# A change to a kernel

A Trainium2 kernel in Tile. Each change is traced through the code before it is run; then its result is given, and at the end why.

## The inputs

From the reference program:

~~~python
D_MODEL = 1024
BATCH = 1
SEQ = 256
DEPTH = 2
HEAD_DIM = 64
N_Q_HEADS = 8
N_KV_HEADS = 2
GQA_GROUP = N_Q_HEADS // N_KV_HEADS
ATTN_WIDTH = N_Q_HEADS * HEAD_DIM
KV_WIDTH = N_KV_HEADS * HEAD_DIM
QKV_COLS = ATTN_WIDTH + 2 * KV_WIDTH
CONV_WIDTH = D_MODEL - ATTN_WIDTH
IN_COLS = QKV_COLS + 3 * CONV_WIDTH
D_FF = 2752
BLOCK = 128
WINDOW = 128
N_BUCKETS = 32
MAX_DISTANCE = 128
GRID_W = 64
ROPE_THETA = 10000.0
SHORT_K = 3
HYENA_EMB = 33
HYENA_FILTER_WIDTH = 64
HYENA_MIN_DECAY = math.log(1e-2) / 0.3
HYENA_MAX_DECAY = math.log(1e-2) / 1.5
EPS = 1e-6
NEG_INF = -1e30
N_EVEN = (DEPTH + 1) // 2
N_ODD = DEPTH // 2
DA_HEADS = 4
DA_HEAD_DIM = 64
DA_WIDTH = DA_HEADS * 2 * DA_HEAD_DIM
CONV_CH = 512
CONV_WIDTH_2 = 31
SB_HEADS = 8
SB_HEAD_DIM = 64
SB_WIDTH = SB_HEADS * SB_HEAD_DIM
N_BRANCH = 3
Q_BLOCK = 128
MAX_POS_OFFSET = 1024
NEG_INF_2 = -1e30
IN_SIZES = (DA_WIDTH, DA_WIDTH, DA_WIDTH, 2 * CONV_CH, SB_WIDTH, SB_WIDTH, SB_WIDTH, N_BRANCH * D_MODEL)
def setup_inputs(seed=0):
    out = dict(first_inputs(seed))
    for name, value in second_inputs(seed + 1).items():
        if name != "x":
            out[name + "_2"] = value
    return out
def setup_inputs(seed=0):
    import zlib
    import numpy as np
    out = dict(_drawn_inputs(seed))
    spreads = {}
    factors = {'a_qk_g': 8.0,
     'a_sink': 8.0,
     'b_conv_b': 5.237,
     'c_qk_g': 8.0,
     'd_conv_b': 2.849,
     'd_f_b1': 3.05,
     'd_f_b2': 3.098,
     'd_f_b3': 3.26,
     'd_f_freq': 4.104,
     'norm_mix_g_2': 6.403,
     'qn_g_2': 8.0,
     'kn_g_2': 8.0,
     'lam_q1_2': 5.177,
     'lam_k1_2': 7.996,
     'lam_q2_2': 4.604,
     'lam_k2_2': 8.0,
     'subln_g_2': 6.625,
     'b_dw_2': 5.596,
     'conv_ln_g_2': 8.0,
     'conv_ln_b_2': 8.0,
     'b_proj_b_2': 6.734}
    for name, (base, spread) in spreads.items():
        noise = np.random.default_rng([zlib.crc32(name.encode()), seed]).standard_normal(out[name].shape)
        drawn = base * np.exp(spread * noise) if base else spread * noise
        out[name] = __import__('jax').numpy.asarray(drawn.astype(out[name].dtype))
    for name, factor in factors.items():
        out[name] = (out[name] * factor).astype(out[name].dtype)
    return out
~~~

## The kernel

This version passes the check below. Parts that the changes do not touch are left out, as marked.

~~~python
import itertools
import math
from contextlib import ExitStack, contextmanager
import numpy as np
import concourse.bass as bass
import concourse.tile as tile
from concourse import mybir
F32 = mybir.dt.float32
F32R = mybir.dt.float32r
BF = mybir.dt.bfloat16
I32 = mybir.dt.int32
AF = mybir.ActivationFunctionType
ALU = mybir.AluOpType
AX = mybir.AxisListType
PSUM = bass.MemoryType.PSUM
DRAM = bass.MemoryType.DRAM
P = 128
S = 256
D = 1024
EPS = 1e-6
NEG = -1e30
NRAW = 4
NHL = 3
OFF = 2000
OFFN = 5000
OFFT = 3000
# ... lines 27 to 32 stand in the diff
    c = {}
    c["c_ident"] = np.eye(P, dtype=f)
    i = np.arange(P)
    c["c_trig"] = np.stack([
        np.where(i[None, :] < i[:, None], f(0), f(NEG)),
        np.where(i[None, :] > i[:, None], f(NEG), f(0)),
        (i[:, None] < i[None, :]).astype(f),
    ], axis=1).astype(f)
    rel = np.arange(511) - 255
    n = np.abs(rel)
    edges = [8, 12, 16, 23, 32, 46, 64, 91]
    b = np.where(n < 8, n, 7 + sum((n >= e).astype(int) for e in edges))
    b = b + np.where(rel > 0, 16, 0)
    oh = np.zeros((32, 512), f)
    ok = n <= 128
    oh[b[ok], np.arange(511)[ok]] = 1.0
    c["c_t5"] = oh
    mk = np.zeros((1, 512), f)
    mk[0, :511][~ok] = NEG
    c["c_t5m"] = mk
    inv = 10000.0 ** (-np.arange(0, 32, 2, dtype=np.float64) / 32)
    t = np.arange(S)
    ang = np.concatenate([(t // 64)[:, None] * inv, (t % 64)[:, None] * inv], axis=1)
    c["c_ax"] = np.stack([np.cos(ang), np.sin(ang)], axis=1).astype(f)
    c["c_inv"] = (10000.0 ** (-np.arange(0, 64, 2, dtype=np.float64) / 64)).astype(f)[None]
    L = S
    tl = np.linspace(0.0, 1.0, L)[:, None]
    w = (2.0 * math.pi / L) * np.arange(L)[:, None]
    fr = np.linspace(1e-4, 15, 16)[None, :]
    c["c_hz"] = np.ascontiguousarray(
        np.concatenate([tl, np.cos(fr * w), -np.sin(fr * w)], axis=1).T).astype(f)
    deltas = np.abs(np.linspace(math.log(1e-2) / 0.3, math.log(1e-2) / 1.5, 512))
    dec = np.exp(-tl * deltas).astype(f)
    dec1 = dec.copy()
    dec1[0] = 0.0
    c["c_hd"] = np.stack([dec, dec1], axis=1)
# ... lines 69 to 74 left out
class Net:
    def __init__(self, tc, es, I, out):
        self.tc, self.nc, self.I, self.out = tc, tc.nc, I, out
        e = es.enter_context
        self.const = e(tc.tile_pool(name="const", bufs=1))
        self.wp = e(tc.tile_pool(name="wp", bufs=1))
        self.pp = e(tc.tile_pool(name="pp", bufs=1))
# ... lines 82 to 85 left out
        self.ph, self.bufs, self.late = None, {}, None
        self.yq, self.yn, self.ht, self.pc = {}, {}, {}, {}
        self.nrm, self.next = None, None
# ... lines 89 to 111 left out
    def t(self, tag, shape, dt=F32, name=None):
        name = name or tag
        if tag in self.side[1]:
            return self.side[0].tile(shape, dt, name=name, tag=tag, bufs=self.side[1][tag])
        if isinstance(self.bufs[tag], str):
            tag = self.bufs[tag]
        return self.ph.tile(shape, dt, name=name, tag=tag, bufs=self.bufs[tag])
    def raw(self, shape):
        return self.wp.tile(shape, F32, name="raw", tag="raw", bufs=NRAW)
    def whl(self, tag, shape, dt=F32R):
        return self.wp.tile(shape, dt, name=tag, tag=tag, bufs=NHL)
    def row4(self, tag, shape, dt=F32):
        return self.pp.tile(shape, dt, name=tag, tag=tag, bufs={"hh": 4, "y": 2, "gt": 1, "macc": 1}[tag])
    def sm(self, shape, dt=F32, name="sm"):
        return self.pp.tile(shape, dt, name=name, tag="sm", bufs=28)
    def vt(self, shape, name):
        return self.pp.tile(shape, F32, name=name, tag="v", bufs=2)
# ... lines 129 to 131 left out
        return self.pp.tile(shape, F32, name=name, tag="ns", bufs=8)
# ... lines 133 to 136 left out
    def fill(self):
        while self.fillers:
            try:
                next(self.fillers[0])
# ... lines 141 to 143 left out
    def pump(self):
# ... lines 145 to 147 left out
        if self.bg is not None:
            next(self.bg, None)
# ... lines 150 to 156 left out
    def wsplit(self, raw, shape, rows=P, tag=None):
# ... lines 158 to 161 left out
        with self.tc.high_priority(offset=OFF), ExitStack() as es:
# ... lines 163 to 165 left out
            self.split_into(raw, hi[:rows], lo[:rows], self.nc.gpsimd if self.fresh > 0 else None)
# ... lines 167 to 173 left out
    def rsqrt(self, v, tiles=None):
        nc = self.nc
        sh = list(v.shape)
        h, a, b = tiles or [self.sm(sh, name="rs") for _ in range(3)]
        hi = h.bitcast(I32)
        nc.vector.tensor_single_scalar(hi, v.bitcast(I32), 1, op=ALU.logical_shift_right)
# ... lines 180 to 197 left out
    def mod_unit(self, key, c):
        nc = self.nc
        cond, w, bias, kinds = self.mods[key]
        first = key == "a0" and c < 2
        cs = slice(c * D, c * D + D)
        wv = w.rearrange("(p k) n -> p k n", k=8)
        acc = self.row4("gt" if first and c == 0 else "macc", [P, D])
        def mac(raw, k):
            if k == 0:
                nc.vector.tensor_scalar(acc, raw, cond[:, 0:1], None, op0=ALU.mult)
            else:
                nc.vector.scalar_tensor_tensor(acc, raw, cond[:, k:k + 1], acc, op0=ALU.mult, op1=ALU.add)
        for k in range(8):
            late = "mraw" in self.bufs
            raw = self.t("mraw", [P, D]) if late else self.raw([P, D])
            nc.sync.dma_start(raw, wv[:, k, cs])
            self.flush()
            if late:
                self.late = lambda raw=raw, k=k: mac(raw, k)
            else:
                mac(raw, k)
# ... lines 219 to 223 left out
        if first:
# ... lines 225 to 261 left out
        nc, I = self.nc, self.I
# ... lines 263 to 280 left out
            for j in range(3):
                nc.sync.dma_start(cw[:, j, :].rearrange("p (q c) -> p q c", c=4),
                                  w[j:j + 1, :].rearrange("o (q p c) -> (o p) q c", p=P, c=4))
            cb = self.param(("cb", key), [P, nq * 4])
            nc.sync.dma_start(cb.rearrange("p (q c) -> p q c", c=4),
                              bias.rearrange("o (q p c) -> (o p) q c", p=P, c=4))
        yield
        for l in range(2):
            gb = self.param(("gb", l), [P, 2, 64])
            nc.sync.dma_start(gb[:, 0, :], I["qn_g_2"][l:l + 1].to_broadcast([P, 64]))
            nc.sync.dma_start(gb[:, 1, :], I["kn_g_2"][l:l + 1].to_broadcast([P, 64]))
            li = 0.8 - 0.6 * math.exp(-0.3 * l)
            gsub = self.param(("gsub", l), [P, 1], I["subln_g_2"][l:l + 1].rearrange("o p -> p o"))
            nc.vector.tensor_scalar(gsub, gsub, float(1.0 - li), None, op0=ALU.mult)
            cols = self.param(("cols", l), [P, 3, 4])
            for i, n in enumerate(("b_dw_2", "conv_ln_g_2", "conv_ln_b_2")):
                nc.sync.dma_start(cols[:, i, :], I[n][l:l + 1].rearrange("o (p c) -> (o p) c", c=4))
            self.param(("br", l), [P, 64], I["b_router_2"][l:l + 1].to_broadcast([P, 64]))
            v = self.t("s1", [P, 4, 64], name="lamv")
            for i, n in enumerate(("lam_q1_2", "lam_k1_2", "lam_q2_2", "lam_k2_2")):
                nc.sync.dma_start(v[:, i, :], I[n][l:l + 1].to_broadcast([P, 64]))
            s = self.sm([P, 2], name="lams")
            for i in range(2):
                nc.vector.tensor_tensor(v[:, 2 * i, :], v[:, 2 * i, :], v[:, 2 * i + 1, :], op=ALU.mult)
            nc.vector.tensor_reduce(s, v[:, 0::2, :], axis=AX.X, op=ALU.add)
            nc.scalar.activation(s, s, AF.Exp)
            o = self.param(("lam", l), [P, 1])
            nc.vector.scalar_tensor_tensor(o, s[:, 0:1], float(li), s[:, 1:2], op0=ALU.add, op1=ALU.subtract)
            yield
    def scale_shift(self, key, c):
        self.ensure(key, c + 1)
        sh, sc = self.mcol[key, c], self.mcol[key, c + 1]
        gs, gg = self.pp.tile([P, 8], F32, name="gs", tag="gs", bufs=2), self.pc["g", key, c]
        self.nc.vector.scalar_tensor_tensor(gs, sc, 1.0, gg, op0=ALU.add, op1=ALU.mult)
        return gs, sh
    def gate_row(self, src):
# ... lines 317 to 325 stand in the diff
        self.sq = nc.scalar.activation(y[:, cs], self.x[t][:, cs], AF.Square, accum_out=q[:, c:c + 1])
        if c == 0:
            nc.vector.tensor_scalar(q[:, 2:3], q[:, 0:1], 1.0 / D, EPS, op0=ALU.mult, op1=ALU.add)
    def norm_rows(self, t):
        nc = self.nc
        y, q = self.yq[t]
        with self.tc.high_priority(offset=OFFN + OFFT * t):
            v = q[:, 3:4]
            nc.vector.scalar_tensor_tensor(v, q[:, 1:2], 1.0 / D, q[:, 2:3], op0=ALU.mult, op1=ALU.add)
            s = self.ns([P, 2], "rn")
            h, a = s[:, 0:1], s[:, 1:2]
            nc.vector.tensor_single_scalar(h.bitcast(I32), v.bitcast(I32), 1, op=ALU.logical_shift_right)
            nc.vector.tensor_scalar(h.bitcast(I32), h.bitcast(I32), -1.0, float(0x5F3759DF), op0=ALU.mult, op1=ALU.add)
            for c in (3.0, 12.0, 768.0):
                nc.vector.scalar_tensor_tensor(a, h, v, h, op0=ALU.mult, op1=ALU.mult)
                nc.vector.scalar_tensor_tensor(h, a, c, h, op0=ALU.subtract, op1=ALU.mult)
            nc.vector.tensor_scalar(y[:, :P], self.ident, h, -1.0 / 8192, op0=ALU.mult, op1=ALU.mult)
        self.yn[t] = y, h
    def normed(self, t):
        if t not in self.yn:
            self.norm_rows(t)
        return self.yn[t]
    def modulated(self, t):
        if t in self.ht:
            return self.ht.pop(t)
        nc = self.nc
        y, _ = self.normed(t)
        (gs, sh), split = self.nrm
        v = self.vt([P, 8, P], "v")
        if split:
            a = self.row4("hh", [P, 8, P], F32R)
            b = self.row4("hh", [P, 8, P], F32R)
        with self.tc.high_priority(offset=OFFN):
            for g in range(2):
                pt = self.psum4("bg")
                for j in range(4):
                    nc.tensor.matmul(pt[:, j, :], self.x[t][:, g * 4 + j::8], y[:, :P], start=(j == 0), stop=(j == 3),
                                     skip_group_check=True)
                for j in range(4):
                    k = g * 4 + j
                    if j % 2:
                        nc.scalar.activation(v[:, k, :], pt[:, j, :], AF.Identity, scale=gs[:, k:k + 1], bias=sh[:, k:k + 1])
                    else:
                        nc.vector.tensor_scalar(v[:, k, :], pt[:, j, :], gs[:, k:k + 1], sh[:, k:k + 1],
# ... lines 370 to 374 left out
    def ahead_norm(self, t):
        if self.nrm is None:
            self.nrm = self.scale_shift(*self.next[0]), self.next[1]
        self.ht[t] = self.modulated(t)
# ... lines 379 to 387 left out
    def load4(self, wv, q, c0, N):
        raw = self.raw([P, 4, N])
        self.nc.sync.dma_start(raw, wv[:, q * 4:q * 4 + 4, c0:c0 + N])
        return raw
    def gemm(self, H, wv, K, c0, N, acc, first=True, last=True):
        nc = self.nc
        for q in range(K // 4):
            raw = self.ahead.pop(0) if self.ahead else self.load4(wv, q, c0, N)
            for h in range(2):
                w = self.wsplit(raw[:, 2 * h:2 * h + 2, :], [P, 2, N])
                for t in range(2):
                    for j in range(2):
                        k = q * 4 + h * 2 + j
                        self.mm3(acc[t][:, :N], H(k, t), (w[0][:, j, :], w[1][:, j, :]),
                                 first and k == 0, last and k == K - 1)
# ... lines 403 to 407 left out
    def resid(self, t, c, acc, gate, mul):
# ... lines 409 to 411 left out
        with self.tc.high_priority(offset=OFFN + OFFT * t):
            nc.vector.scalar_tensor_tensor(tmp, acc, mul, gate[:, cs], op0=ALU.mult, op1=ALU.mult)
            nc.vector.tensor_tensor(self.x[t][:, cs], self.x[t][:, cs], tmp, op=ALU.add)
            self.ssq_half(t, c)
    def last_gemm(self, units, gate, extra, mul=1.0):
# ... lines 417 to 420 left out
        for i, (mk, a) in enumerate(units):
# ... lines 422 to 425 left out
            if i < n - NHL - extra:
# ... lines 427 to 431 left out
        for t in range(2):
            for c in range(2):
                for i, w, a in tail:
                    self.mm3(acc[t][c], a(t), w(c), i == 0, i == n - 1)
                self.resid(t, c, acc[t][c], gate, mul)
            if t == 0:
                self.wait = self.sq
            self.ahead_norm(t)
    def k_units(self, w, H, sizes, tag, extra):
# ... lines 441 to 443 left out
        def mk(i):
            def f():
                q, j = divmod(i, 2)
                if j == 0:
                    raw = hold[q] = self.raw([P, 2, D])
                    w(raw, q)
# ... lines 450 to 476 left out
    def ffn(self, w1, w3, w2, norm, gate_fn, first):
        nc = self.nc
        bufs = dict(b4=3, s1=7, s2=4) if first else dict(mraw=6)
        with self.phase(G=24, sl=4, rt2=2, **bufs):
            H = self.begin(*norm)
            if first:
                self.more_mods()
                self.bg = self.setup()
            w1v = w1.rearrange("(p k) n -> p k n", k=8)
            w3v = w3.rearrange("(p k) n -> p k n", k=8)
            G = {}
            for n in range(6):
                if n < 5:
# ... lines 490 to 492 left out
                    N = 512
                else:
                    acc = [self.psum("mm") for _ in range(2)]
                    for q in range(2):
                        raw = self.raw([P, 4, 2, 192])
                        for m, wv in enumerate((w1v, w3v)):
                            nc.sync.dma_start(raw[:, :, m, :], wv[:, q * 4:q * 4 + 4, 2560:2752])
                        for h in range(2):
                            w = self.wsplit(raw[:, 2 * h:2 * h + 2], [P, 2, 2, 192])
# ... lines 502 to 507 left out
                    N = 192
# ... lines 509 to 511 left out
            if first:
                for _ in self.bg:
                    pass
                self.bg = None
            gate = gate_fn()
            def load(raw, q):
                if q < 10:
                    nc.sync.dma_start(raw, w2[q * 256:q * 256 + 256].rearrange("(k p) n -> p k n", p=P))
                else:
                    nc.sync.dma_start(raw[:, 0, :], w2[2560:2688])
                    nc.sync.dma_start(raw[:64, 1, :], w2[2688:2752])
            sizes = [P] * 21 + [64]
            XT = XTRA["ffn0" if first else "ffn"]
# ... lines 525 to 528 left out
            self.last_gemm(self.k_units(load, HG, sizes, *XT), gate, XT[1], 0.5)
# ... lines 530 to 552 left out
    def qkT(self, Q, K, gcol):
# ... lines 554 to 558 left out
        for t in range(2):
# ... lines 560 to 567 left out
            for g in range(2):
                gs = slice(g * 64, g * 64 + 64)
                if gcol is not None:
                    nc.vector.tensor_scalar(kz[g][gs, ts], pk[gs, :P], gcol[gs, 1:2], None, op0=ALU.mult)
                else:
                    nc.vector.tensor_copy(kz[g][gs, ts], pk[gs, :P])
# ... lines 574 to 624 left out
    def padded(self, src, pl, pr):
        nc = self.nc
        o = self.t("pad", [P, 4, pl + S + pr])
        nc.gpsimd.memset(o[:, :, 0:pl], 0.0)
        if pr:
            nc.gpsimd.memset(o[:, :, pl + S:pl + S + pr], 0.0)
# ... lines 631 to 653 left out
    def out_proj(self, w, parts, gate, xt):
        nc = self.nc
        wa = [w[0:512].rearrange("(k p) n -> p k n", p=P), w[512:1024].rearrange("(p k) n -> p k n", k=4)]
        def load(raw, q):
            i = 1 - q // 2
            nc.sync.dma_start(raw, wa[i][:, (q % 2) * 2:(q % 2) * 2 + 2, :])
# ... lines 660 to 662 left out
        self.last_gemm(self.k_units(load, H, [P] * 8, *xt), gate, xt[1])
    def t5_bias(self, table):
        nc, I = self.nc, self.I
# ... lines 666 to 692 left out
    def mixer_ab(self, w_in, w_out, norm, gate_fn):
        nc, I = self.nc, self.I
        with self.phase(G=6, b4=6, mraw=2, kz=2, e2=4, pad=1, B4=3, rt2=2):
            gcol, sink, cw, cb = (self.pc[k] for k in (("gcol",), ("sink",), ("cw", "ab"), ("cb", "ab")))
            H = self.begin(*norm)
# ... lines 698 to 728 left out
        nc, I = self.nc, self.I
# ... lines 730 to 807 left out
    def mixer_cd(self, w_in, w_out, norm, gate_fn):
        nc, I = self.nc, self.I
        with self.phase(G=4, b4=5, kz=2, e2=6, pad=2, B4=6, rt2="e2", w1=3, tab=1):
            ax = self.t("w1", [P, 2, 2, 32], name="ax")
# ... lines 812 to 820 left out
            H = self.begin(*norm)
# ... lines 822 to 824 left out
            for t in range(2):
                r = self.t("b4", [P, 640], name="rope")
                for i, (h0, nh) in enumerate(((0, 8), (8, 2))):
                    xv = T[t][:, h0 * 64:(h0 + nh) * 64].rearrange("p (h d e) -> p h d e", d=32, e=2)
                    rv = r[:, h0 * 64:(h0 + nh) * 64].rearrange("p (h e d) -> p h e d", d=32, e=2)
                    for e, op in ((0, ALU.subtract), (1, ALU.add)):
                        tmp = self.t("w1", [P, 8, 32], name="rtmp")
# ... lines 832 to 873 left out
            for c in range(4):
# ... lines 875 to 881 left out
                y = self.t("w1", [P, S], name="yc")
# ... lines 883 to 887 left out
    def setup2(self):
        nc, I = self.nc, self.I
# ... lines 890 to 898 left out
        pi = self.sm([P, 2], I32, name="posi")
# ... lines 900 to 912 left out
        nc.vector.tensor_single_scalar(a.bitcast(I32), r.bitcast(I32), 0x7FFFFFFF, op=ALU.bitwise_and)
# ... lines 914 to 921 left out
        nc, I = self.nc, self.I
# ... lines 923 to 972 left out
        nc, I = self.nc, self.I
# ... lines 974 to 1034 left out
        nc, I = self.nc, self.I
# ... lines 1036 to 1053 left out
    def dwconv(self, u, cw, cols):
        nc = self.nc
        o = self.t("B4", [P, 4, S], name="dw")
# ... lines 1057 to 1159 left out
    def mixer2(self, l, norm, gate_fn):
        nc, I = self.nc, self.I
        with self.phase(G=5, mraw=2, b4=6, b2=5, rt2="b2"):
            es = self.open_side(B4=2, pad=1, b3=1, e2=4, cw=1, tap=1)
            H = self.begin(*norm)
# ... lines 1165 to 1175 left out
            self.ring = self.open_side(ring=3)
# ... lines 1177 to 1184 left out
            mh = [self.row4("hh", [P, 8, P], F32R) for _ in range(4)]
            bb = self.row4("gt", [P, D])
            nc.sync.dma_start(bb, I["b_proj_b_2"][l:l + 1].to_broadcast([P, D]))
            pr = {0: (ya, I["w_proj_a_2"][l].rearrange("(k p) n -> p k n", p=P)),
                  1: (yb, I["w_proj_b_2"][l].rearrange("(p k) n -> p k n", k=4)),
                  2: (yc, I["w_proj_c_2"][l].rearrange("(k p) n -> p k n", p=P))}
            for n, i in enumerate((0, 2, 1)):
                G = gates(i)
                (h, lo), w = pr[i]
# ... lines 1194 to 1212 left out
            gate = gate_fn()
            w = I["w_out_2"][l].rearrange("(k p) n -> p k n", p=P)
            def load(raw, q):
                nc.sync.dma_start(raw, w[:, 2 * q:2 * q + 2, :])
            xt = XTRA["mix2"]
            self.last_gemm(self.k_units(load, lambda k, t: (mh[2 * t][:, k, :], mh[2 * t + 1][:, k, :]), [P] * 8, *xt), gate, xt[1])
    def route(self, hT, l):
        nc, I = self.nc, self.I
# ... lines 1221 to 1261 left out
        pp = self.psum("bg")
# ... lines 1263 to 1268 left out
        pos1, posm = r2("pos1"), r2("posm")
        nc.vector.scalar_tensor_tensor(pos1, pp[:, :P].rearrange("p (t e) -> p t e", t=2), 1.0, sel,
                                       op0=ALU.add, op1=ALU.mult)
        nc.vector.tensor_scalar(posm, pos1, -1.0, None, op0=ALU.add)
        cnt = self.t("r", [P, 65], name="cnt")
        nc.vector.tensor_copy(cnt[:, :64], pp[:, 128:192])
        nc.vector.tensor_copy(cnt[:64, 64:65], pp[:64, 192:193])
        return tuple([a[:, t, :] for t in range(2)] for a in (pos1, posm, wt)) + (cnt,)
    def overflow_list(self, pos1, w, cnt):
# ... lines 1278 to 1281 left out
        for dst, t_, src in ((ovb, tmp, cnt[:32, :64]), (ovc[:, 0:1], ovc[:, 1:2], cnt[:64, 64:65])):
# ... lines 1283 to 1291 left out
        oq = self.t("w1", [32, 2, 64], name="oq")
# ... lines 1293 to 1299 left out
        ohT = self.t("w1", [64, 2, 32], name="ohT")
        nc.vector.tensor_copy(ohT, pt[:64, 0:2, :32])
        pt = self.psum4("bg")
        for t in range(2):
            nc.tensor.transpose(pt[:64, t, :], pos1[t], self.ident)
            nc.tensor.transpose(pt[:64, 2 + t, :], w[t], self.ident)
        pw = self.t("yy", [64, 4, P], name="pw")
        nc.vector.tensor_copy(pw, pt[:64])
        ps = self.psum("bg")
        first = True
        for t in range(2):
            nc.tensor.matmul(ps[:, t * 32:t * 32 + 32], pw[:, t, :], ohT[:, 0, :], start=first, stop=False,
                             skip_group_check=True)
            first = False
# ... lines 1314 to 1319 left out
        pov = self.t("r", [P, 2, 36], name="pov")
        wov = self.t("r", [P, 2, 36], name="wov")
        nc.vector.memset(pov, -1.0)
        nc.vector.memset(wov, 0.0)
        nc.vector.tensor_scalar(pov[:, :, :32], ps[:, 0:64].rearrange("p (t j) -> p t j", t=2), -1.0, None, op0=ALU.add)
        nc.vector.tensor_copy(wov[:, :, :32], ps[:, 64:128].rearrange("p (t j) -> p t j", t=2))
        el = self.t("r", [1, 40], I32, name="el")
        nc.vector.memset(el, 0)
        nc.vector.tensor_copy(el[:, :33], ps[0:1, 128:161])
        return pov, wov, el
    def swiglu_rows(self, ps):
        nc = self.nc
        sl = self.t("w1", [P, S], name="sl2")
        g = self.t("w1", [P, S], name="g2")
        nc.scalar.activation(sl, ps[:, :S], AF.Silu)
        nc.vector.tensor_tensor(g, ps[:, S:], sl, op=ALU.mult)
        return g
    def pair_in(self, xd, c0, W):
        nc = self.nc
        ps = self.psum("bg")
        for m in range(2):
            for k in range(8):
                for e in range(2):
                    nc.tensor.matmul(ps[e * 64:e * 64 + 64, m * S:m * S + S], xd(k, c0 + e * 64), W[e][m](k),
                                     start=(m == 0 and k == 0), stop=(k == 7), skip_group_check=True)
        return ps
    def pair_out(self, ps, W, Dw, cw, gate):
        nc = self.nc
        g = self.swiglu_rows(ps)
        pt = self.psum4("tr")
        for k in range(2):
            nc.tensor.transpose(pt[:, k, :], g[:, k::2], self.ident)
        for t in range(2):
            nc.tensor.transpose(pt[:, 2 + t, :], Dw[t][:, cw:cw + P], self.ident)
        gT = self.t("w1", [P, 2, P], name="gT")
        nc.scalar.activation(gT, pt[:, 0:2, :], AF.Copy)
        Sm = self.t("w1", [P, 2, P], F32R, name="Sm")
        ws = self.sm([P, 1], name="ws")
        nc.vector.tensor_scalar(Sm, pt[:, 2:4, :], 0.0, None, op0=ALU.is_gt)
        nc.vector.tensor_reduce(ws, pt[:, 2:4, :], axis=AX.XY, op=ALU.add)
        yh = self.t("yy", [P, D], F32R, name="yh")
        yl = self.t("yy", [P, D], F32R, name="yl")
        for c in range(2):
            cs = slice(c * 512, c * 512 + 512)
            py = self.psum("mm")
            for k in range(2):
                for e in range(2):
                    nc.tensor.matmul(py[e * 64:e * 64 + 64, :], gT[:, k, e * 64:e * 64 + 64], W[e][2](k)[:, cs],
                                     start=(k == 0), stop=(k == 1))
# ... lines 1369 to 1375 stand in the diff
            for c in range(2):
                cs = slice(c * 512, c * 512 + 512)
                ps = self.psum("mm")
                for i, (Sm, yh, yl) in enumerate(pairs):
                    nc.tensor.matmul(ps, Sm[:, t, :], yh[:, cs], start=(i == 0), stop=False)
                    nc.tensor.matmul(ps, Sm[:, t, :], yl[:, cs], start=False, stop=(i == n - 1))
# ... lines 1382 to 1390 stand in the diff
        nc.vector.tensor_tensor(self.x[t][:, cs], self.x[t][:, cs], ps, op=ALU.add)
    def load_w8(self, src, slot):
        nc = self.nc
        if slot in ("hl", "yy", "y", "v"):
            sh = [P, 4 * S]
            a = [self.whl(x, sh, F32) if slot == "hl" else self.t("yy", sh, name="ws") if slot == "yy" else
                 self.row4("y", sh) if slot == "y" else self.vt(sh, "vs") for x in ("whi", "wlo")]
            for i in range(2):
                nc.sync.dma_start(a[i], src[:, i, :])
            return a
        w = self.raw([P, 2, 4 * S]) if slot == "raw" else self.t("ring", [P, 2, 4 * S])
        nc.sync.dma_start(w, src)
        return [w[:, 0, :], w[:, 1, :]]
    def load_pair(self, l, experts, slots):
        out = [[], []]
        for n in ("w1_2", "w3_2", "w2_2"):
            w = self.I[n][l]
            for o, e in zip(out, experts):
                s = w[e:e + 1] if isinstance(e, int) else w[bass.ds(e, 1)]
                if n == "w2_2":
                    a = self.load_w8(s.rearrange("o (p k) n -> p (o k) n", k=2), next(slots))
                    o.append(lambda k, a=a: a[k])
                else:
                    a = self.load_w8(s.rearrange("o (p h k) n -> p (o h) (k n)", h=2, k=4), next(slots))
                    o.append(lambda k, a=a: a[k // 4][:, (k % 4) * S:(k % 4) * S + S])
        return out
    def shared_in(self, l, hT, SL):
        nc, I = self.nc, self.I
        sw, gT = [], self.pp.tile([P, 2, 2, P], F32, name="gTs", tag="wr", bufs=1)
        for n in ("ws1_2", "ws3_2"):
            sw.append(self.load_w8(I[n][l].rearrange("(p h k) n -> p h (k n)", h=2, k=4), next(SL)))
        acc = [self.psum("mm") for _ in range(2)]
        for t in range(2):
            for m in range(2):
                for k in range(8):
                    nc.tensor.matmul(acc[t][:, m * S:m * S + S], hT[t][:, k, :],
                                     sw[m][k // 4][:, (k % 4) * S:(k % 4) * S + S],
                                     start=(m == 0 and k == 0), stop=(k == 7), skip_group_check=True)
        for t in range(2):
            g = self.swiglu_rows(acc[t])
            pt = self.psum4("tr")
            for k in range(2):
# ... lines 1433 to 1440 stand in the diff
                py = self.psum("mm")
                for k in range(2):
                    self.nc.tensor.matmul(py, gT[:, t, k, :], w[k][:, cs], start=(k == 0), stop=(k == 1))
                self.add_gated(t, cs, py, gate)
    def overflow_dispatch(self, xo, Dw, pov, wov, hh, hl, gs, sh):
        nc = self.nc
        Dh = self.t("w1", [P, 2, 2, 64], F32R, name="Dho")
        for t in range(2):
            nc.vector.tensor_tensor(Dh[:, t], self.iota[:, None, :].to_broadcast([P, 2, 64]),
                                    pov[:, t, 0:2, None].to_broadcast([P, 2, 64]), op=ALU.is_equal)
            nc.vector.tensor_tensor(Dw[:, t], Dh[:, t].bitcast(F32),
                                    wov[:, t, 0:2, None].to_broadcast([P, 2, 64]), op=ALU.mult)
        for kk in range(2):
            ps = self.psum4("mm")
            for j in range(4):
                k = kk * 4 + j
                for t in range(2):
                    dv = Dh[:, t].rearrange("p e s -> p (e s)")
                    for i, h in enumerate((hh, hl)):
                        nc.tensor.matmul(ps[:, j, :], h[t][:, k, :], dv, start=(j == 0 and t == 0 and i == 0),
                                         stop=(t == 1 and i == 1), skip_group_check=True)
            for j in range(4):
                k = kk * 4 + j
                nc.scalar.activation(xo[:, k, :], ps[:, j, :], AF.Identity, scale=gs[:, k:k + 1], bias=sh[:, k:k + 1])
    def dispatch(self, h, posm, w, hh, hl, gs, sh):
        nc = self.nc
        Dh, Dw = [], []
        es = slice(h * 4, h * 4 + 4)
        for t in range(2):
            d = self.t("D2", [P, 4, 64], F32R, name="Dh")
            nc.vector.tensor_tensor(d, self.iota[:, None, :].to_broadcast([P, 4, 64]),
                                    posm[t][:, es, None].to_broadcast([P, 4, 64]), op=ALU.is_equal)
            dw = self.t("D2", [P, S], name="Dw")
            nc.vector.tensor_tensor(dw.rearrange("p (e s) -> p e s", e=4), d.bitcast(F32),
                                    w[t][:, es, None].to_broadcast([P, 4, 64]), op=ALU.mult)
            Dh.append(d)
            Dw.append(dw)
        xd = self.t("xd", [P, 8, S])
        for kk in range(4):
            ps = self.psum("mm")
            for j in range(2):
                k = kk * 2 + j
                for t in range(2):
                    for n, a in enumerate((hh, hl)):
                        nc.tensor.matmul(ps[:, j * S:j * S + S], a[t][:, k, :], Dh[t], start=(j + t + n == 0),
                                         stop=(t + n == 2), skip_group_check=True)
            for j in range(2):
                k = kk * 2 + j
                if j == 0:
                    nc.scalar.activation(xd[:, k, :], ps[:, :S], AF.Identity, scale=gs[:, k:k + 1], bias=sh[:, k:k + 1])
                else:
                    nc.vector.tensor_scalar(xd[:, k, :], ps[:, S:], gs[:, k:k + 1], sh[:, k:k + 1],
                                            op0=ALU.mult, op1=ALU.add)
        return xd, Dw
    def moe(self, l, gate_fn):
        nc, I = self.nc, self.I
        with self.ring, self.phase(r=7, r2=8, D2=8, w1=8, yy=6, xd=2):
            hT = self.begin(f"b{l}", 3, False)
            gs, sh = self.mds
            hh, hl = [], []
            for t in range(2):
                y, r = self.yn.pop(t)
                a = self.row4("hh", [P, 8, P], F32R)
                b = self.row4("hh", [P, 8, P], F32R)
                nc.gpsimd.tensor_scalar(y, self.x[t], r, -1.0 / 8192, op0=ALU.mult, op1=ALU.mult)
                v = y.rearrange("t (p k) -> t k p", k=8)
                nc.scalar.activation(a, v, AF.Copy)
                nc.gpsimd.tensor_tensor(b, v, a.bitcast(F32), op=ALU.subtract)
                hh.append(a)
# ... lines 1510 to 1517 stand in the diff
            nw = self.load_pair(l, [0, 1], SL)
            pairs = []
            for h in range(16):
                xd, Dw = nxt
                for pr in range(2):
                    W, e = nw, h * 4 + pr * 2 + 2
# ... lines 1524 to 1566 stand in the diff
            for c in range(2):
                self.ssq_half(t, c)
    def store_x(self, dst):
        for t in range(2):
            self.nc.sync.dma_start(dst[t * P:t * P + P], self.x[t])
    def bias8(self, key, b, n):
        return self.param(("bm", key), [P, n, 8], b.rearrange("o (c p k) -> (o p) c k", p=P, k=8))
    def start_mods(self):
        I = self.I
        self.cond = [self.cond_cols(I["c"], "cond1")]
        self.mods["a0"] = (self.cond[0], I["w_mod"][0], self.bias8("a0", I["b_mod"][0:1], 9), "ccr" * 3)
        self.norm_param("a0", 0, I["norm_g"][0, 0:1])
        self.fillers.append(self.mod("a0"))
    def more_mods(self):
        I = self.I
        cond = self.cond_cols(I["c_2"], "cond2")
        self.mods["a1"] = (self.cond[0], I["w_mod"][1], self.bias8("a1", I["b_mod"][1:2], 9), "ccr" * 3)
        for l in range(2):
            self.mods[f"b{l}"] = (cond, I["w_mod_2"][l], self.bias8(f"b{l}", I["b_mod_2"][l:l + 1], 6),
                                  ["c", "c", "r"] * 2)
        self.fillers += [self.mod(k) for k in ("a1", "b0", "b1")]
    def gate(self, key, c):
        self.ensure(key, c)
        return self.gate_row(self.md[key][:, c * D:c * D + D])
    def sub1(self, l, i):
        I = self.I
        key = f"a{l}"
        norm = key, 3 * i
        self.next = [((f"a{l}", 3 * i + 3), True), ((f"a{l + 1}", 0), True), (("b0", 0), True)][0 if i < 2 else 1 + l]
        def gate():
            return self.gate(key, 3 * i + 2)
        if i == 1:
            self.pace = PACE["mix"]
            (self.mixer_ab, self.mixer_cd)[l](I["w_in"][l], I["w_out"][l], norm, gate)
        else:
            self.pace = PACE["ffn"]
            j = i // 2
            self.ffn(I["ffn_w1"][l, j], I["ffn_w3"][l, j], I["ffn_w2"][l, j], norm, gate, l == 0 and i == 0)
    def sub2m(self, l):
        self.pace = PACE["mix2"]
        key = f"b{l}"
        self.next = (key, 3), False
        self.mixer2(l, (key, 0), lambda: self.gate(key, 2))
# ... lines 1610 to 1615 stand in the diff
        yield from self.t5_bias(self.I["rel_table"])
        yield from self.hyena()
        yield from self.setup2()
    def run(self):
        I = self.I
        self.load_x(I["x"][0])
        self.start_mods()
        for l in range(2):
            for i in range(3):
                self.sub1(l, i)
        for l in range(2):
            self.sub2m(l)
            self.sub2f(l)
        self.store_x(self.out[0])
NAMES = """x c rel_table norm_g w_mod b_mod w_in w_out ffn_w1 ffn_w3 ffn_w2 a_qk_g a_sink b_conv_w b_conv_b c_qk_g
d_conv_w d_conv_b d_f_w1 d_f_b1 d_f_w2 d_f_b2 d_f_w3 d_f_b3 d_f_w4 d_f_freq d_skip c_2 positions_2 w_mod_2 b_mod_2
norm_mix_g_2 norm_ffn_g_2 w_in_2 qn_g_2 kn_g_2 lam_q1_2 lam_k1_2 lam_q2_2 lam_k2_2 subln_g_2 w_proj_a_2 w_dw_2 b_dw_2
conv_ln_g_2 conv_ln_b_2 w_proj_b_2 b_proj_b_2 w_proj_c_2 w_out_2 w_router_2 b_router_2 w1_2 w3_2 w2_2 ws1_2 ws3_2
ws2_2""".split()
def kernel(**inputs):
    import concourse.bacc as bacc
    from concourse.bass_utils import run_bass_kernel_spmd
    nc = bacc.Bacc("TRN2", target_bir_lowering=False, num_devices=1)
    arrays, aps = {}, {}
    for name in NAMES:
        arrays["in_" + name] = np.ascontiguousarray(inputs[name])
    for name, a in constants().items():
        arrays["in_" + name] = a
    for name, a in arrays.items():
        aps[name[3:]] = nc.dram_tensor(name, a.shape, mybir.dt.from_np(a.dtype), kind="ExternalInput").ap()
    out = nc.dram_tensor("out_0", (1, S, D), F32, kind="ExternalOutput").ap()
    with tile.TileContext(nc) as tc:
        with ExitStack() as es:
            Net(tc, es, aps, out).run()
    r = run_bass_kernel_spmd(nc, [arrays], core_ids=[0])
    return r.results[0]["out_0"]
~~~

## The check

Each version is built for the chip and then run in the instruction-level simulator with its race detector on. The run must end, and the outputs must be finite and agree with the reference within bounds. A version can fail by a data race, a semaphore race, a deadlock, NaN or inf, wrong values, a read of memory that it has not written, or a refusal by the build. The simulator fills memory that was never written with NaN and refuses most reads of bytes that still belong to an earlier tile. Tile gives a tile its slot at its first write; tiles of one tag take their slots in the order in which the code first writes them, while other ready work may be reordered; a deadlock over slots is found when the kernel is built.

## Change 1, to the kernel above

~~~diff
--- before.py
+++ after.py
@@ -27,6 +27,7 @@
 QUIET = (2, 1)
 FRESH = 3
 XTRA = {"ffn0": ("b4", 0), "ffn": ("mraw", 0), "ab": ("G", 3), "cd": ("G", 2), "mix2": ("G", 2)}
+LOOP = 12
 PACE = {"ffn": 1.4, "mix": 0.5, "mix2": 1.0}
 def constants():
     f = np.float32
@@ -317,9 +318,9 @@
         t = self.row4("gt", [P, D])
         self.nc.sync.dma_start(t, src.to_broadcast([P, D]))
         return t
-    def ssq_half(self, t, c, again=False):
-        nc = self.nc
-        if c == 0 and not again:
+    def ssq_half(self, t, c):
+        nc = self.nc
+        if c == 0:
             self.yq[t] = (self.row4("y", [P, D]), self.ns([P, 4], "ssq"))
         y, q = self.yq[t]
         cs = slice(c * 512, c * 512 + 512)
@@ -1369,7 +1370,7 @@
             nc.vector.scalar_tensor_tensor(py, py, ws, gate[:, cs], op0=ALU.mult, op1=ALU.mult)
             self.split_into(py, yh[:, cs], yl[:, cs])
         return Sm, yh, yl
-    def combine(self, pairs, norm=None):
+    def combine(self, pairs, norm=False):
         nc = self.nc
         n = len(pairs)
         for t in range(2):
@@ -1382,9 +1383,9 @@
                 with self.tc.high_priority(offset=OFFN if norm else 0):
                     nc.vector.tensor_tensor(self.x[t][:, cs], self.x[t][:, cs], ps, op=ALU.add)
                     if norm:
-                        self.ssq_half(t, c, norm == "again")
+                        self.ssq_half(t, c)
             if norm:
-                self.norm_rows(t)
+                self.ahead_norm(t)
     def add_gated(self, t, cs, ps, gate):
         nc = self.nc
         nc.vector.tensor_tensor(ps, ps, gate[:, cs], op=ALU.mult)
@@ -1433,8 +1434,8 @@
                 nc.tensor.transpose(pt[:, k, :], g[:, k::2], self.ident)
             nc.scalar.activation(gT[:, t], pt[:, 0:2, :], AF.Copy)
         return gT
-    def shared_out(self, l, gT, gate, SL):
-        w = self.load_w8(self.I["ws2_2"][l].rearrange("(p k) n -> p k n", k=2), next(SL))
+    def shared_out(self, l, gT, gate):
+        w = self.load_w8(self.I["ws2_2"][l].rearrange("(p k) n -> p k n", k=2), "yy")
         for t in range(2):
             for c in range(2):
                 cs = slice(c * 512, c * 512 + 512)
@@ -1510,8 +1511,9 @@
                 hl.append(b)
             with self.tc.high_priority(offset=OFFN):
                 pos1, posm, w, cnt = self.route(hT, l)
-            slots = ["ring"] * 3 + ["raw"] * NRAW + ["hl"] * NHL
-            SL = itertools.chain(slots, ["yy"] * 2, itertools.cycle(["y", "v"] + slots))
+            one, two = ["ring"] * 3 + ["hl"] * NHL, ["raw"] * NRAW + ["y", "v"]
+            SL = itertools.chain(["ring"] * 3 + ["raw"] * NRAW + ["hl"] * NHL, ["yy"] * 2, ["y", "v", "ring", "ring"],
+                                 itertools.cycle(two + one))
             gate = gate_fn()
             gT = self.shared_in(l, hT, SL)
             nxt = self.dispatch(0, posm, w, hh, hl, gs, sh)
@@ -1524,43 +1526,43 @@
                     if e < 64:
                         nw = self.load_pair(l, [e, e + 1], SL)
                     ps = self.pair_in(lambda k, c: xd[:, k, c:c + 64], pr * P, W)
-                    if pr == 0 and h:
+                    if pr == 0 and pairs:
                         self.combine(pairs)
                         pairs = []
                     if pr == 0 and h == 2:
-                        self.shared_out(l, gT, gate, SL)
-                    if pr == 0:
-                        pass
-                    elif h < 15:
+                        self.shared_out(l, gT, gate)
+                    if pr and h < 15:
                         nxt = self.dispatch(h + 1, posm, w, hh, hl, gs, sh)
-                    else:
-                        xo = self.t("xd", [P, 8, P], name="xo")
-                        Do = self.t("D2", [P, 2, 2, 64], name="Do")
-                        self.overflow_dispatch(xo, Do, pov, wov, hh, hl, gs, sh)
                     pairs.append(self.pair_out(ps, W, Dw, pr * P, gate))
                 if h == 3:
-                    pov, wov, el = self.overflow_list(pos1, w, cnt)
-            self.combine(pairs, l == 0 and "first")
+                    over = self.overflow_list(pos1, w, cnt)
+                if h == LOOP:
+                    self.combine(pairs)
+                    pairs = []
+                    self.overflow(l, over, hh, hl, gs, sh, gate, one)
             if l == 0:
                 wv = I["w_in_2"][1].rearrange("(p k) n -> p k n", k=8)
                 self.ahead = [self.load4(wv, q, c * 512, 512) for c in range(2) for q in range(2)]
-            slots = itertools.chain(["ring"] * 3, ["hl"] * 3)
-            n = nc.values_load(el[0:1, 32:33], min_val=0, max_val=31)
-            with self.tc.For_i(0, n, 2):
-                W = self.load_pair(l, [nc.sync.value_load(el[0:1, i:i + 1], min_val=0, max_val=63) for i in range(2)], slots)
-                def advance():
-                    for a in (pov, wov):
-                        s = self.t("w1", [P, 2, 36], name="shf")
-                        nc.vector.tensor_copy(s, a)
-                        nc.vector.tensor_copy(a[:, :, :34], s[:, :, 2:])
-                    s = self.t("w1", [1, 40], I32, name="els")
-                    nc.vector.tensor_copy(s, el)
-                    nc.vector.tensor_copy(el[:, :30], s[:, 2:32])
-                    self.overflow_dispatch(xo, Do, pov, wov, hh, hl, gs, sh)
-                dw = [Do[:, t].rearrange("p e s -> p (e s)") for t in range(2)]
-                pair = self.pair_out(self.pair_in(lambda k, c: xo[:, k, c:c + 64], 0, W), W, dw, 0, gate)
-                self.combine([pair], l == 0 and "again")
-                advance()
+            self.combine(pairs, l == 0)
+    def overflow(self, l, over, hh, hl, gs, sh, gate, slots):
+        nc = self.nc
+        pov, wov, el = over
+        n = nc.values_load(el[0:1, 32:33], min_val=0, max_val=31)
+        with self.tc.For_i(0, n, 2):
+            W = self.load_pair(l, [nc.sync.value_load(el[0:1, i:i + 1], min_val=0, max_val=63) for i in range(2)],
+                               iter(slots))
+            xo = self.t("yy", [P, 8, P], name="xo")
+            Do = self.t("D2", [P, 2, 2, 64], name="Do")
+            self.overflow_dispatch(xo, Do, pov, wov, hh, hl, gs, sh)
+            dw = [Do[:, t].rearrange("p e s -> p (e s)") for t in range(2)]
+            self.combine([self.pair_out(self.pair_in(lambda k, c: xo[:, k, c:c + 64], 0, W), W, dw, 0, gate)])
+            for a in (pov, wov):
+                s = self.t("w1", [P, 2, 36], name="shf")
+                nc.vector.tensor_copy(s, a)
+                nc.vector.tensor_copy(a[:, :, :34], s[:, :, 2:])
+            s = self.t("w1", [1, 40], I32, name="els")
+            nc.vector.tensor_copy(s, el)
+            nc.vector.tensor_copy(el[:, :30], s[:, 2:32])
     def load_x(self, src):
         for t in range(2):
             self.nc.sync.dma_start(self.x[t], src[t * P:t * P + P])
@@ -1610,6 +1612,7 @@
     def sub2f(self, l):
         key = f"b{l}"
         self.ensure(key, 5)
+        self.next = ("b1", 0), True
         self.moe(l, lambda: self.gate(key, 5))
     def setup(self):
         yield from self.params()
~~~

### Trace

1. The diff in order.
   - `LOOP = 12`: a new constant, read in `moe`.
   - `ssq_half`: loses `again`; tag `y`, tag `ns`.
   - `combine`: `norm` becomes a bool; it now calls `ahead_norm(t)`, which touches tags `v`, `hh` and PSUM `bg`.
   - `shared_out`: loads into two `yy` tiles and no longer draws from `SL`.
   - `moe`: `one` and `two` replace `slots`; a new `SL`; `xo` and `Do` move out of tags allocated at h = 15; `overflow` is called at h == 12.
   - `overflow`: a `For_i` with weights in `one`, `xo` in tag `yy`, `Do` in `D2`, dispatch at the top and shifts at the bottom.
   - `sub2f`: sets `self.next = ("b1", 0), True`.

2. Which pairs are accumulated, and when? At h=0, pr=0, `pairs` is empty and `if pr == 0 and pairs` skips. At h=1, pr=0, the two pairs of h=0 are combined. At h=12, pr=0, those of h=11 are combined, then both pairs of h=12 are appended. `if h == LOOP` combines them and clears the list. At h=13, pr=0, the list is empty and nothing is added twice. After h=15 the last two are combined by `self.combine(pairs, l == 0)`. Every pair enters x once.

3. Does the loop compute the right overflow rows? `over` is bound at h=3, before h=12. Trip 0 dispatches from `pov[:, t, 0:2]`, uses `el[0:1, 0]` and `el[0:1, 1]`, then shifts all three left by two. The next trip reads the shifted entries. The old order dispatched before the loop and again after the shift, so the same rows are served. The shift comes after the reads in program order, and Tile tracks those dependencies.

4. Do `xo` and `Do` fit? `xo` is [128, 8, 128] fp32, 4096 bytes per partition, as are `yh` and `yl` at [128, 1024]. In the loop `yy` holds `xo`, `yh`, `yl`: three of six. The pairs were combined just before, so no older `yh`/`yl` is still needed. `D2` holds `Do` and the prefetched `Dw` of h=13, within eight. `w1` holds `Dho`, `sl2`, `g2`, `gT`, `Sm` and shift temporaries, recycled within eight. These tags are enough.

5. Which weight slots are live across the loop? The draws from `SL` are counted. Indices 0–2 ring, 3–6 raw, 7–9 hl, 10–11 yy, 12 y, 13 v, 14–15 ring; from 16 the cycle runs raw×4, y, v, ring×3, hl×3. `shared_in` draws two (0, 1). Each `load_pair` draws six: 3 names × 2 experts.
   - Pair 0: 2–7, ring, raw×4, hl.
   - Pair 1: 8–13, hl, hl, yy, yy, y, v.
   - Pair 2: 14–19, ring, ring, raw×4.
   - Pair 3: 20–25, y, v, ring×3, hl.
   - Pair 4: 26–31, hl, hl, raw×4.
   The period is twelve draws, two pairs, so every even pair from 4 on is hl, hl, raw×4 and every odd one from 3 on is y, v, ring×3, hl. `shared_out` passes "yy" and does not shift the count.

6. At h=12, pr=1, e = 48 + 2 + 2 = 52, so `nw` is pair 26: hl, hl, raw×4. Its first two draws are the w1 of experts 52 and 53. They are written before the loop and read by `pair_in` at h=13, pr=0, after the loop. So two of the `NHL = 3` slots of `whi`, and two of `wlo`, stay occupied for the whole loop. Pair 25's single hl tile is read for the last time in the `pair_in` of h=12, pr=1, and frees the third.

7. What does the loop ask of those tags? `iter(slots)` with `one` gives ring, ring, ring, hl, hl, hl. Load order is w1 e0, w1 e1, w3 e0 in ring; w3 e1, w2 e0, w2 e1 in hl. Pair 26 holds no ring tile and pair 25's are done, so ring's three are available. For hl, one slot is available.
   - w3 e1 takes it. It is read only in `pair_in`, whose other operands are in ring, so it can be released.
   - w2 e0 then takes the same slot.
   - w2 e1 needs a slot while w2 e0 holds the only usable one and pair 26 holds the other two.

8. Can w2 e0 be released before w2 e1 is loaded? The reads are in `pair_out`: `for c`, `for k`, `for e`, `W[e][2](k)[:, cs]`. The order is (c0,k0,e0), (c0,k0,e1), (c0,k1,e0), and so on to c1,k1,e1. The second matmul needs w2 e1. The fourth-from-first e0 read and all later e0 reads come after it in code order, in the same PSUM tile for c=0. Could the scheduler hoist all e0 matmuls? For c=0 both e write one bank, and TensorE instructions on one bank keep queue order, so (c0,k1,e0) stays behind (c0,k0,e1). The release of w2 e0 therefore waits on w2 e1, whose first write waits on that release. Pair 26 cannot release either, as its readers stand after the loop and write a `bg` tile, which takes its slot after the `bg` tile of the body's `pair_in`. The cycle closes.

9. Could the draws have been miscounted through a left-out line? `shared_in`, `load_pair`, `load_w8` and the relevant part of `moe` are printed through the prefetch, and none draws more. Alignment would need the preamble to end at 14 or 20; it ends at 16.

10. The tail: at l=0, `self.ahead` takes all four raw tiles, then `ahead_norm` calls `scale_shift("b1", 0)`, which calls `ensure("b1", 1)`. In this phase `mraw` is absent, so `mod_unit` would draw `raw`. Whether those columns are already done depends on left-out pacing lines; it stays open. `hh` is free by then since the last dispatch is h=14's call for h=15, and `y`/`v` of pair 31 are released after its `pair_in`.

11. Weighing: the arithmetic of the moved overflow holds. The hl slots do not: two are pinned across the `For_i` by pair 26 while the body needs two at once, and only one remains. This is certain when the build allocates slots, independent of n at run time. The possible raw shortage of step 10 would be the same kind of failure, later. The forecast is a slot deadlock found at the build.

Verdict before the run: it deadlocks (chance of passing: 8 in 100).

### Result

The version deadlocked.

~~~text
DeadlockException: Deadlock detected!
Tile gt_17084 (needed by I-17085, InstDMACopy from kernel.py::1188) is waiting for a slot of tag 'gt' (without tag= or offset=, a tile's tag is its name) of pool 'pp' (bufs=1); all of that tag's slots are held by gt_11415.
Tile whi_14826 (needed by I-14790, BassTileLoopBlock from kernel.py::1551) is waiting for a slot of tag 'whi' (without tag= or offset=, a tile's tag is its name) of pool 'wp' (bufs=3); only 2 of that tag's slots are held (by whi_14617, whi_14621), but this control-flow block can't start until as many are free as its body uses.
Tile raw_15070 (needed by I-15071, InstDMACopy from kernel.py::1403) is waiting for a slot of tag 'raw' (without tag= or offset=, a tile's tag is its name) of pool 'wp' (bufs=4); all of that tag's slots are held by raw_14625, raw_14627, raw_14629, raw_14631.
Tile y_15197 (needed by I-15199, InstDMACopy from kernel.py::1400) is waiting for a slot of tag 'y' (without tag= or offset=, a tile's tag is its name) of pool 'pp' (bufs=2); all of that tag's slots are held by y_14978, y_14979.
Tile vs_15201 (needed by I-15203, InstDMACopy from kernel.py::1400) is waiting for a slot of tag 'v' of pool 'pp' (bufs=2); all of that tag's slots are held by vs_14982, vs_14983.
If the tiles on a line above must be live at the same time, raise bufs= for their tag or give some of them another tag.
  line 1650, in kernel: with tile.TileContext(nc) as tc:
~~~

## Trying a fix

Steps 5 to 8 found it: `whi_14617` and `whi_14621` are pair 26's w1 tiles, and the loop block `I-14790` needs all `NHL = 3`. As step 9 counts, the preamble ends at 16; ending at 14 makes even pairs `two`, leaving `one` free for `overflow`.

~~~diff
--- before.py
+++ after.py
@@ -1513,5 +1513,5 @@
                 pos1, posm, w, cnt = self.route(hT, l)
             one, two = ["ring"] * 3 + ["hl"] * NHL, ["raw"] * NRAW + ["y", "v"]
-            SL = itertools.chain(["ring"] * 3 + ["raw"] * NRAW + ["hl"] * NHL, ["yy"] * 2, ["y", "v", "ring", "ring"],
+            SL = itertools.chain(["ring"] * 3 + ["raw"] * NRAW + ["hl"] * NHL, ["yy"] * 2, ["y", "v"],
                                  itertools.cycle(two + one))
             gate = gate_fn()
~~~

Pair 26 becomes raw×4, y, v, so all ring and hl slots are free for the loop. Pair 2 now draws y and v straight after pair 1, but pair 1's readers need nothing from pair 2. The loop may need all eight `w1` slots, which earlier temporaries release. The main risk is step 10: `self.ahead` fills `raw`, and an unfinished `ensure("b1", 1)` would want more. That rests on left-out pacing lines, and a pass remains the likelier result. Chance of passing: 75 in 100.

The patched version passed the check.

The pass confirms the new alignment and settles the doubt about `raw` for the check. The patched version was not run on a chip. It cures the fault. Pair 2's y and v loads now wait for pair 1's `pair_out`. Passing `overflow` ring×3, hl, y, v instead would ask for one hl slot, and one is free; this was not tried. "makes even pairs `two`" fails for pair 0: ring, raw×4, hl. "needs all `NHL = 3`": the message proves at least two.

## Why change 1 failed

The rule comes from the message: a control-flow block "can't start until as many are free as its body uses". Here the readers of the missing slots stand behind the block in the code, and the `bg` tile they write takes its slot after the body's `bg` tile, so they cannot go ahead of the block and it waits for itself. Before the change the loop stood after the last pairs: `if e < 64` had ended the expert prefetch, and all readers of earlier hl tiles stood ahead of the loop.

On a chip. The build stops while the instructions are being ordered, so no program exists and nothing reaches a chip.

The trace in hindsight. The forecast was right. The draw count of step 5, the two pinned hl tiles of step 6 and step 7's single free slot decided it.

Step 1's "move out of tags allocated at h = 15" is false for `Do`, which stays in `D2`; only `xo` changes its tag, from `xd` to `yy`.

Step 6's "in the `pair_in` of h=12, pr=1" is false: pair 25's hl draw is its sixth, the `w2_2` of its second expert, which is read in `pair_out`. That call also stands before the loop, so the third slot is free all the same.

Step 7's "w3 e1 takes it" and "w2 e0 then takes the same slot" are false: by the message the block cannot start, so no body load takes a slot. Its "whose other operands are in ring" omits `xo`, which is in `yy`.

Step 8's "The fourth-from-first e0 read" is false: there are four e0 reads, and the second to the fourth follow the first e1 read. Its cycle between w2 e0 and w2 e1 inside the body is not the one reported either: the block waits for slots before any load of its body.

Step 9's "14 or 20" names two ends that align the pairs with the rotation, but only 14 clears the loop: from 20, pair 26 would draw `one`, all of ring and hl.

Step 10 rested on left-out pacing lines; the patched version keeps that tail, and its pass settles the doubt for the check.

To carry over. When a `For_i` is moved between a weight prefetch and its readers, count the rotation's draws to find which slots the prefetched tiles hold, and compare what remains of each tag with what the loop body needs before the block may start.
